# A change to a kernel

A Trainium2 kernel in Tile. Each change is traced through the code before it is run; then its result is given, and at the end why.

## The inputs

From the reference program:

~~~python
D_MODEL = 1024
BATCH = 1
SEQ = 128
DEPTH = 2
DEC_BATCH = 1
DEC_SEQ = 512
PAST_LEN = 128
GRID_W = 64
SC_WIDTH = D_MODEL // 2
SC_KERNEL = 3
N_HEADS = 8
QK_DIM = 64
V_DIM = 2 * QK_DIM
ATTN_WIDTH = N_HEADS * V_DIM
CF_WIDTH = D_MODEL // 2
CF_KERNEL = 31
D_FF = 4 * D_MODEL
N_BRANCH = 3
Q_BLOCK = 128
ROPE_BASE = 10000.0
EPS = 1e-6
IN_SIZES = (SC_WIDTH, SC_WIDTH, SC_WIDTH,
            N_HEADS * 2 * QK_DIM, N_HEADS * 2 * QK_DIM, ATTN_WIDTH,
            2 * CF_WIDTH, D_MODEL, D_MODEL, D_MODEL)
IN_COLS = 3 * SC_WIDTH + 2 * N_HEADS * 2 * QK_DIM + ATTN_WIDTH + 2 * CF_WIDTH + N_BRANCH * D_MODEL
kernel_name = "hybrid_diff_flow_gated_branches_step"
_drawn_inputs = setup_inputs
def setup_inputs(seed: int = 0) -> dict:
    key = jax.random.key(seed)
    ks = jax.random.split(key, 40)
    def nrm(i, shape, scale):
        return jax.random.normal(ks[i], shape, jnp.float32) * scale
    def gain(i, shape):
        return 1.0 + 0.05 * jax.random.normal(ks[i], shape, jnp.float32)
    D, L = D_MODEL, DEPTH
    return {
        "x_prompt": nrm(0, (BATCH, SEQ, D), 1.0),
        "x_sample": nrm(1, (DEC_BATCH, DEC_SEQ, D), 1.0),
        "cache_k": nrm(2, (DEC_BATCH, L, PAST_LEN, N_HEADS, 2, QK_DIM), 1.0),
        "cache_v": nrm(3, (DEC_BATCH, L, PAST_LEN, N_HEADS, V_DIM), 1.0),
        "c": nrm(4, (DEC_BATCH, D), 1.0),
        "c_ctx": nrm(5, (D,), 1.0),
        "w_mod": nrm(6, (L, D, 6 * D), 0.5 * D ** -0.5),
        "b_mod": nrm(7, (L, 6 * D), 0.02),
        "g_pre_mix": gain(8, (L, D)),
        "g_post_mix": gain(9, (L, D)),
        "g_pre_mlp": gain(10, (L, D)),
        "g_post_mlp": gain(11, (L, D)),
        "w_in": nrm(12, (L, D, IN_COLS), D ** -0.5),
        "sc_conv_w": nrm(13, (L, SC_KERNEL, SC_WIDTH), SC_KERNEL ** -0.5),
        "sc_w_out": nrm(14, (L, SC_WIDTH, D), SC_WIDTH ** -0.5),
        "lam_q1": nrm(15, (L, QK_DIM), 0.1),
        "lam_k1": nrm(16, (L, QK_DIM), 0.1),
        "lam_q2": nrm(17, (L, QK_DIM), 0.1),
        "lam_k2": nrm(18, (L, QK_DIM), 0.1),
        "subln_g": gain(19, (L, V_DIM)),
        "attn_w_out": nrm(20, (L, ATTN_WIDTH, D), ATTN_WIDTH ** -0.5),
        "cf_conv_w": nrm(21, (L, CF_KERNEL, CF_WIDTH), CF_KERNEL ** -0.5),
        "cf_conv_b": nrm(22, (L, CF_WIDTH), 0.02),
        "cf_ln_g": gain(23, (L, CF_WIDTH)),
        "cf_ln_b": nrm(24, (L, CF_WIDTH), 0.02),
        "cf_w_out": nrm(25, (L, CF_WIDTH, D), CF_WIDTH ** -0.5),
        "cf_b_out": nrm(26, (L, D), 0.02),
        "w_o": nrm(27, (L, D, D), D ** -0.5),
        "w_ff1": nrm(28, (L, D, D_FF), D ** -0.5),
        "w_ff2": nrm(29, (L, D_FF, D), D_FF ** -0.5),
    }
def setup_inputs(seed=0):
    import zlib
    import numpy as np
    out = dict(_drawn_inputs(seed))
    spreads = {}
    factors = {'g_post_mlp': 3.016,
     'lam_q1': 7.766,
     'lam_k1': 8.0,
     'lam_q2': 26.003,
     'lam_k2': 6.938,
     'subln_g': 24.623,
     'cf_conv_b': 8.0,
     'cf_ln_g': 27.529,
     'cf_ln_b': 64.0,
     'cf_b_out': 47.271,
     'g_post_mix': 2.789}
    for name, (base, spread) in spreads.items():
        noise = np.random.default_rng([zlib.crc32(name.encode()), seed]).standard_normal(out[name].shape)
        drawn = base * np.exp(spread * noise) if base else spread * noise
        out[name] = __import__('jax').numpy.asarray(drawn.astype(out[name].dtype))
    for name, factor in factors.items():
        out[name] = (out[name] * factor).astype(out[name].dtype)
    return out
~~~

## The kernel

This version passes the check below.

~~~python
import math
from contextlib import ExitStack
import numpy as np
import concourse.bass as bass
import concourse.tile as tile
from concourse import mybir
from concourse._compat import with_exitstack
from concourse.masks import make_identity
F32 = mybir.dt.float32
F32R = mybir.dt.float32r
AF = mybir.ActivationFunctionType
ALU = mybir.AluOpType
AX = mybir.AxisListType
P = 128
D = 1024
KD = D // P
DEPTH = 2
TC = 128
TL = 512
T = TC + TL
TH = T // 2
NH = 8
QK = 64
SCT = 4
CFT = 4
SC_K = 3
CF_K = 31
CHUNKS = (4, 8, 8, 8, 4)
GRID_W = 64
EPS = 1e-6
CH = 64
W_BG, W_CG, W_XI, W_Q, W_K, W_ZA, W_ZG, W_GA, W_GB, W_GC = 0, 4, 8, 12, 20, 28, 32, 36, 44, 52
NB_IN = 60
PARAMS = [
    ("g_pre_mix", KD), ("g_post_mix", KD), ("g_pre_mlp", KD), ("g_post_mlp", KD), ("b_mod", 6 * KD),
    ("sc_w", SCT * SC_K), ("cf_w", CFT * CF_K), ("cf_b", CFT), ("ln_g", CFT), ("ln_b", CFT),
    ("cf_b_out", KD), ("subln", 1), ("lam", 4 * QK),
]
OFF = {}
_o = 0
for _n, _s in PARAMS:
    OFF[_n] = (_o, _s)
    _o += _s
NPAR = _o
UW = 688
PAD = CF_K // 2
NU = 49
NW = 5
NRAW = 3
@with_exitstack
def trunk_kernel(ctx: ExitStack, tc: tile.TileContext, xT, crow, wmod, win, wv, wa, wc, wattn, wo, wff1, wff2,
                 par, ck, cv, rope, yT, nk, nv):
    nc = tc.nc
    cst = ctx.enter_context(tc.tile_pool(name="cst", bufs=1))
    lay = ctx.enter_context(tc.tile_pool(name="lay", bufs=2))
    wp = ctx.enter_context(tc.tile_pool(name="wp", bufs=1))
    up = ctx.enter_context(tc.tile_pool(name="up", bufs=1))
    sm = ctx.enter_context(tc.tile_pool(name="sm", bufs=1))
    psP = ctx.enter_context(tc.tile_pool(name="psP", bufs=3, space=bass.MemoryType.PSUM))
    psS = ctx.enter_context(tc.tile_pool(name="psS", bufs=2, space=bass.MemoryType.PSUM))
    dr = ctx.enter_context(tc.tile_pool(name="dr", bufs=1, space=bass.MemoryType.DRAM))
    uid = [0]
    def nm(s):
        uid[0] += 1
        return f"{s}_{uid[0]}"
    def U(dt=F32, w=T):
        return up.tile([P, UW], dt, tag="U", name=nm("u"), bufs=NU)[:, :w]
    def PP():
        return psP.tile([P, 2, 512], F32, tag="P", name=nm("pp"))
    def PS():
        return psS.tile([P, 512], F32, tag="S", name=nm("ps"))
    def f(ap):
        return ap.bitcast(F32)
    def two(ap):
        return ap.rearrange("p (a b) -> p a b", a=2)
    HALF = [(0, TH), (TH, T)]
    SEG = [[(0, TC, 0), (TC, TH, 1)], [(TH, T, 1)]]
    ident = cst.tile([P, P], F32, name="ident")
    make_identity(nc, ident)
    ones = cst.tile([P, P], F32, name="ones")
    nc.vector.memset(ones, 1.0)
    mhalf = cst.tile([P, 5], F32, name="mhalf")
    nc.vector.memset(mhalf, -0.5)
    rp = cst.tile([P, 2, TL], F32, name="rp")
    def raw_load(src):
        r = wp.tile([P, KD * P], F32, tag="raw", name=nm("raw"), bufs=NRAW)
        nc.sync.dma_start(r, src)
        return r
    def wblock(src, eng=None):
        r = raw_load(src)
        wh = wp.tile([P, KD * P], F32R, tag="wh", name=nm("wh"), bufs=NW)
        wl = wp.tile([P, KD * P], F32R, tag="wl", name=nm("wl"), bufs=NW)
        nc.scalar.copy(wh, r)
        (eng or nc.vector).tensor_sub(wl, r, f(wh))
        return wh, wl
    def gemm(outs, wb, rhs, ks, koff=0):
        wh, wl = wb
        n = len(ks)
        for i, k in enumerate(ks):
            hi, lo = rhs[k]
            s = slice((i + koff) * P, (i + koff + 1) * P)
            for o, a, b in outs:
                nc.tensor.matmul(o, wh[:, s], hi[:, a:b], start=(i == 0), stop=False)
            for o, a, b in outs:
                nc.tensor.matmul(o, wh[:, s], lo[:, a:b], start=False, stop=False)
            for o, a, b in outs:
                nc.tensor.matmul(o, wl[:, s], hi[:, a:b], start=False, stop=(i == n - 1))
    R8 = list(range(KD))
    R4 = R8[:4]
    def proj(wb, rhs, ks=R8, koff=0):
        pt = PP()
        gemm([(pt[:, i, :TH], *HALF[i]) for i in range(2)], wb, rhs, ks, koff)
        return pt[:, :, :TH]
    def proj_half(wb, rhs, hf, ks=R8, koff=0):
        pt = PS()
        gemm([(pt[:, :TH], *HALF[hf])], wb, rhs, ks, koff)
        return pt[:, :TH]
    def stat(s, c0, c1, inv_n, power, cuts=None, pos=None):
        n = c1 - c0
        ch = CH if n % P else P
        nch = n // ch
        ps = PS()
        for j in range(nch):
            o = c0 + j * ch
            o = o if pos is None else pos(o)
            nc.tensor.matmul(ps[:ch, j:j + 1], s[:, o:o + ch], ones[:, 0:1], start=True, stop=True)
        v = sm.tile([P, 5], F32, tag="st", name=nm("st"), bufs=4)[:ch, :nch]
        if power:
            nc.vector.tensor_scalar(v, ps[:ch, :nch], inv_n, EPS, op0=ALU.mult, op1=ALU.add)
            nc.gpsimd.tensor_tensor(v, v, mhalf[:ch, :nch], op=ALU.pow)
        else:
            nc.vector.tensor_scalar(v, ps[:ch, :nch], inv_n, None, op0=ALU.mult)
        dg = U()
        dv = dg[:ch, :n].rearrange("p (a b) -> p a b", b=ch)
        nc.vector.tensor_mul(dv, ident[:ch, None, :ch].to_broadcast([ch, nch, ch]),
                             v[:, :, None].to_broadcast([ch, nch, ch]))
        if n == TH:
            pb = PS()
            nc.tensor.matmul(pb[:, :TH], ones[:ch, :], dg[:ch, :TH], start=True, stop=True)
            return pb[:, :TH]
        pb = PP()
        cuts = cuts or HALF
        for i, (a, b) in enumerate(cuts):
            nc.tensor.matmul(pb[:, i, :b - a], ones[:ch, :], dg[:ch, a:b], start=True, stop=True)
        return pb if cuts is not HALF else pb[:, :, :TH]
    def sq_acc(acc, src, a, b, first):
        if first:
            nc.scalar.activation(acc[:, a:b], src, AF.Square)
        else:
            q = U()
            nc.scalar.activation(q[:, a:b], src, AF.Square)
            nc.gpsimd.tensor_add(acc[:, a:b], acc[:, a:b], q[:, a:b])
    def modulate(x, acc, G, B, h, hf):
        a, b = HALF[hf]
        pb = stat(acc, a, b, 1.0 / D, True)
        rs = U()
        nc.scalar.copy(rs[:, a:b], pb)
        for k in range(KD):
            t = U()
            for s, e, g in SEG[hf]:
                nc.vector.scalar_tensor_tensor(t[:, s:e], x[k][:, s:e], G[:, k, g:g + 1], rs[:, s:e],
                                               op0=ALU.mult, op1=ALU.mult)
                nc.scalar.activation(h[k][0][:, s:e], t[:, s:e], AF.Identity, bias=B[:, k, g:g + 1])
                nc.vector.scalar_tensor_tensor(h[k][1][:, s:e], t[:, s:e], B[:, k, g:g + 1], f(h[k][0])[:, s:e],
                                               op0=ALU.add, op1=ALU.subtract)
    def residual(xsrc, m, acc, E, hf, nacc):
        a, b = HALF[hf]
        xs = []
        for k in range(KD):
            xk = U()
            nc.sync.dma_start(xk[:, a:b], xsrc[k][:, a:b])
            xs.append(xk)
        pb = stat(acc, a, b, 1.0 / D, True)
        rs = U()
        nc.scalar.copy(rs[:, a:b], pb)
        for k in range(KD):
            for s, e, g in SEG[hf]:
                nc.vector.scalar_tensor_tensor(m[k][:, s:e], m[k][:, s:e], E[:, k, g:g + 1], rs[:, s:e],
                                               op0=ALU.mult, op1=ALU.mult)
            nc.vector.tensor_add(m[k][:, a:b], m[k][:, a:b], xs[k][:, a:b])
            if nacc is not None:
                sq_acc(nacc, m[k][:, a:b], a, b, k == 0)
    def hl():
        return U(F32R), U(F32R)
    def split(t, hi, lo, eng=None):
        nc.scalar.copy(hi, t)
        nc.vector.tensor_sub(lo, t, f(hi))
    def load_par(l):
        p = lay.tile([P, NPAR], F32, tag="par", name=nm("par"))
        nc.sync.dma_start(p, par[l])
        mod = lay.tile([P, 6 * KD, 2], F32, tag="mod", name=nm("mod"))
        der = lay.tile([P, 4, KD, 2], F32, tag="der", name=nm("der"))
        return p, mod, der
    def pr(p, name, shape=None):
        o, s = OFF[name]
        a = p[:, o:o + s]
        return a if shape is None else a.rearrange(shape[0], **shape[1])
    def cond():
        cb = [[U(w=D // 2) for _ in range(2)] for _ in range(2)]
        for g in range(2):
            for i in range(2):
                nc.sync.dma_start(cb[g][i], crow[:, g, i * D // 2:(i + 1) * D // 2])
                nc.scalar.activation(cb[g][i], cb[g][i], AF.Silu)
        return cb
    def modvec(l, st, j, cb):
        p, mod, der = st
        part = sm.tile([P, KD, 2, 2], F32, tag="part", name=nm("part"), bufs=2)
        for m in range(KD):
            r = raw_load(wmod[l, j * KD + m])
            for g in range(2):
                for i in range(2):
                    junk = U(w=D // 2)
                    nc.vector.tensor_tensor_reduce(out=junk, in0=r[:, i * D // 2:(i + 1) * D // 2], in1=cb[g][i],
                                                   op0=ALU.mult, op1=ALU.add, scale=1.0, scalar=0.0,
                                                   accum_out=part[:, m, g, i:i + 1])
        sl = mod[:, j * KD:(j + 1) * KD, :]
        o = OFF["b_mod"][0] + j * KD
        nc.vector.tensor_add(sl, part[:, :, :, 0], p[:, o:o + KD, None].to_broadcast([P, KD, 2]))
        nc.vector.tensor_add(sl, sl, part[:, :, :, 1])
        which = {1: (0, "g_pre_mix"), 2: (1, "g_post_mix"), 4: (2, "g_pre_mlp"), 5: (3, "g_post_mlp")}.get(j)
        if which is not None:
            i, gn = which
            g = pr(p, gn)[:, :, None].to_broadcast([P, KD, 2])
            if j in (1, 4):
                nc.vector.scalar_tensor_tensor(der[:, i], sl, 1.0, g, op0=ALU.add, op1=ALU.mult)
            else:
                nc.vector.tensor_mul(der[:, i], sl, g)
    st = [None, None]
    st[0] = load_par(0)
    x = [U() for _ in range(KD)]
    acc = U()
    for k in range(KD):
        nc.sync.dma_start(x[k], xT[k])
        sq_acc(acc, x[k], 0, T, k == 0)
    cb = cond()
    modvec(0, st[0], 1, cb)
    modvec(0, st[0], 0, cb)
    nc.sync.dma_start(rp, rope)
    h = [hl() for _ in range(KD)]
    for hf in range(2):
        modulate(x, acc, st[0][2][:, 0], st[0][1][:, 0:KD], h, hf)
    xsrc = xT
    for l in range(DEPTH):
        p, mod, der = st[l]
        lam_init = 0.8 - 0.6 * math.exp(-0.3 * l)
        def mt(i):
            return wblock(win[l, i])
        cw = pr(p, "cf_w", ("p (a b) -> p a b", dict(b=CF_K)))
        def pads(g):
            nc.gpsimd.memset(g[:, 0:PAD], 0.0)
            nc.gpsimd.memset(g[:, PAD + TC:2 * PAD + TC], 0.0)
            nc.gpsimd.memset(g[:, 2 * PAD + T:3 * PAD + T], 0.0)
        def pos(t):
            return t if t < TC else t + PAD
        ZW = T + PAD
        def conv(g, j):
            z = U(w=ZW)
            nc.scalar.activation(z, g[:, PAD:PAD + ZW], AF.Identity, bias=pr(p, "cf_b")[:, j:j + 1],
                                 scale=cw[:, j, PAD:PAD + 1])
            cz.append(z)
            for k in range(CF_K):
                if k != PAD:
                    nc.vector.scalar_tensor_tensor(z, g[:, k:k + ZW], cw[:, j, k:k + 1], z, op0=ALU.mult, op1=ALU.add)
                    yield
        cz = []
        gt = []
        wbs = [mt(i) for j in range(2) for i in (W_ZG + j, W_ZA + j)]
        for j in range(2):
            gt.append(U(w=UW))
            pads(gt[j])
        for hf in range(2):
            for j in range(2):
                pg = proj_half(wbs[2 * j], h, hf)
                pa = proj_half(wbs[2 * j + 1], h, hf)
                a = HALF[hf][0]
                for s, e, _ in SEG[hf]:
                    o = gt[j][:, PAD + pos(s):PAD + pos(s) + e - s]
                    nc.scalar.activation(o, pg[:, s - a:e - a], AF.Sigmoid)
                    nc.vector.tensor_mul(o, pa[:, s - a:e - a], o)
        def cgate(j):
            gt.append(U(w=UW))
            pads(gt[j])
            pg = proj(mt(W_ZG + j), h)
            pa = proj(mt(W_ZA + j), h)
            for i in range(2):
                a = HALF[i][0]
                for s, e, _ in SEG[i]:
                    o = gt[j][:, PAD + pos(s):PAD + pos(s) + e - s]
                    nc.scalar.activation(o, pg[:, i, s - a:e - a], AF.Sigmoid)
                    nc.vector.tensor_mul(o, pa[:, i, s - a:e - a], o)
        def taps():
            for j in range(CFT):
                yield from conv(gt[j], j)
        tap = taps()
        lv = pr(p, "lam", ("p (a b) -> p a b", dict(a=4)))
        ls = sm.tile([P, 4], F32, tag="lam", name=nm("lam"), bufs=2)
        for i in range(2):
            nc.vector.tensor_tensor_reduce(out=U(w=QK), in0=lv[:, 2 * i], in1=lv[:, 2 * i + 1], op0=ALU.mult,
                                           op1=ALU.add, scale=1.0, scalar=0.0, accum_out=ls[:, i:i + 1])
        nc.scalar.activation(ls[:, 0:2], ls[:, 0:2], AF.Exp)
        nc.vector.tensor_sub(ls[:, 2:3], ls[:, 1:2], ls[:, 0:1])
        nc.vector.tensor_scalar(ls[:, 3:4], ls[:, 2:3], lam_init, None, op0=ALU.subtract)
        nlam = ls[:, 3:4]
        gsub = sm.tile([P, 1], F32, tag="gsub", name=nm("gsub"), bufs=2)
        nc.vector.tensor_scalar(gsub, pr(p, "subln"), 1.0 - lam_init, None, op0=ALU.mult)
        WENG = nc.gpsimd
        def v_pair(pi):
            wbs = [wblock(wv[l, 2 * pi + i], WENG) for i in range(2)]
            vt = [hl() for _ in range(2)]
            vc = [sm.tile([P, 2, P], F32R, tag="vc", name=nm("vc"), bufs=4) for _ in range(2)]
            vo = sm.tile([P, 2 * P], F32, tag="vo", name=nm("vo"), bufs=2)
            cvt = sm.tile([P, 2 * P], F32, tag="cvt", name=nm("cvt"), bufs=2)
            nc.sync.dma_start(cvt, cv[l, :, 2 * pi * P:(2 * pi + 2) * P])
            for i in range(2):
                split(cvt[:, i * P:(i + 1) * P], vt[i][0][:, 0:P], vt[i][1][:, 0:P])
            for t0 in range(0, 5, 2):
                tts = [t for t in (t0, t0 + 1) if t < 5]
                pt = PP()
                for ti, tt in enumerate(tts):
                    o = pt[:, ti, :2 * P]
                    for k in range(KD):
                        wh, wl = wbs[k // 4]
                        s = slice((k % 4) * 2 * P, (k % 4 + 1) * 2 * P)
                        ts = slice(tt * P, (tt + 1) * P)
                        nc.tensor.matmul(o, h[k][0][:, ts], wh[:, s], start=(k == 0), stop=False)
                        nc.tensor.matmul(o, h[k][0][:, ts], wl[:, s], start=False, stop=False)
                        nc.tensor.matmul(o, h[k][1][:, ts], wh[:, s], start=False, stop=(k == KD - 1))
                for ti, tt in enumerate(tts):
                    if tt == 0:
                        nc.scalar.copy(vo, pt[:, ti, :2 * P])
                        nc.sync.dma_start(nv[l, :, 2 * pi * P:(2 * pi + 2) * P], vo)
                        for i in range(2):
                            split(vo[:, i * P:(i + 1) * P], vc[i][:, 0], vc[i][:, 1])
                lt = [t for t in tts if t > 0]
                i0 = lt[0] - t0
                for i in range(2):
                    src = pt[:, i0:i0 + len(lt), i * P:(i + 1) * P]
                    ds = [vt[i][c][:, lt[0] * P:(lt[-1] + 1) * P].rearrange("p (a b) -> p a b", b=P) for c in range(2)]
                    nc.scalar.copy(ds[0], src)
                    nc.vector.tensor_sub(ds[1], src, f(ds[0]))
            return vt, vc
        def qk_head(hd, isk):
            pt = proj(wblock(win[l, (W_K if isk else W_Q) + hd], WENG), h)
            r = U()
            if isk:
                nc.scalar.copy(two(r), pt)
            else:
                nc.scalar.activation(two(r), pt, AF.Copy, scale=QK ** -0.5)
            sw = U(w=TL)
            for q4 in range(4):
                o = q4 * 32
                i = (q4 ^ 1) * 32
                nc.sync.dma_start(sw[o:o + 32, :], r[i:i + 32, TC:])
            nc.gpsimd.tensor_mul(sw, sw, rp[:, 1])
            t = U(w=TL)
            nc.gpsimd.tensor_mul(t, r[:, TC:], rp[:, 0])
            nc.vector.tensor_add(t, t, sw)
            hi, lo = hl()
            if not isk:
                split(t, hi[:, :TL], lo[:, :TL])
                split(r[:, :TC], hi[:, TL:], lo[:, TL:])
                return [(hi, lo)]
            split(t, hi[:, TC:], lo[:, TC:])
            ckt = sm.tile([P, P], F32, tag="ckt", name=nm("ckt"), bufs=2)
            nc.sync.dma_start(ckt, ck[l, hd])
            split(ckt, hi[:, :TC], lo[:, :TC])
            nc.sync.dma_start(nk[l, hd], r[:, :TC])
            kc = sm.tile([P, 2, P], F32R, tag="kc", name=nm("kc"), bufs=2)
            split(r[:, :TC], kc[:, 0], kc[:, 1])
            return [(hi, lo), kc]
        def softmax(S, n, view):
            mx = sm.tile([P, 2], F32, tag="mx", name=nm("mx"), bufs=4)
            su = sm.tile([P, 2], F32, tag="su", name=nm("su"), bufs=4)
            pp = [U() for _ in range(2)]
            for c in range(2):
                nc.vector.tensor_reduce(mx[:, c:c + 1], S[c], axis=AX.XY if view else AX.X, op=ALU.max, negate=True)
                o = pp[c][:, :n]
                nc.scalar.activation(two(o) if view else o, S[c], AF.Exp, bias=mx[:, c:c + 1],
                                     accum_out=su[:, c:c + 1])
            nc.vector.reciprocal(su, su)
            nc.vector.tensor_mul(su[:, 1:2], su[:, 1:2], nlam)
            nc.gpsimd.tensor_scalar(pp[1][:, :n], pp[1][:, :n], su[:, 1:2], None, op0=ALU.mult)
            nc.vector.scalar_tensor_tensor(pp[0][:, :n], pp[0][:, :n], su[:, 0:1], pp[1][:, :n],
                                           op0=ALU.mult, op1=ALU.add)
            return pp[0]
        def three(out, A, B, start, stop):
            nc.tensor.matmul(out, A[0], B[0], start=start, stop=False)
            nc.tensor.matmul(out, A[0], B[1], start=False, stop=False)
            nc.tensor.matmul(out, A[1], B[0], start=False, stop=stop)
        def scores(qp, kp, qt):
            S = []
            qs = slice(qt * P, (qt + 1) * P)
            for c in range(2):
                pt = PP()
                r = slice(c * QK, (c + 1) * QK)
                for i in range(2):
                    ks = slice(i * TH, (i + 1) * TH)
                    three(pt[:, i, :TH], (qp[0][r, qs], qp[1][r, qs]), (kp[0][r, ks], kp[1][r, ks]), True, True)
                S.append(pt[:, :, :TH])
            return softmax(S, T, True)
        def ctx_scores(qp, kc):
            pt = PP()
            qs = slice(TL, T)
            for c in range(2):
                r = slice(c * QK, (c + 1) * QK)
                three(pt[:, c, :TC], (qp[0][r, qs], qp[1][r, qs]), (kc[r, 0], kc[r, 1]), True, True)
            return softmax([pt[:, c, :TC] for c in range(2)], TC, False)
        def values(aa, ac, v, vc):
            o = U()
            po = PS()
            for kt in range(5):
                ks = slice(kt * P, (kt + 1) * P)
                pa = PS()
                for qt in range(4):
                    nc.tensor.transpose(pa[:, qt * P:(qt + 1) * P], aa[qt][:, ks], ident)
                ah, al = hl()
                nc.scalar.copy(ah[:, :TL], pa)
                nc.vector.tensor_sub(al[:, :TL], pa, f(ah)[:, :TL])
                three(po, (v[0][:, ks], v[1][:, ks]), (ah[:, :TL], al[:, :TL]), kt == 0, kt == 4)
            nc.scalar.copy(o[:, TC:], po)
            pa = PS()
            nc.tensor.transpose(pa[:, :TC], ac[:, :TC], ident)
            ah, al = hl()
            nc.scalar.copy(ah[:, :TC], pa[:, :TC])
            nc.vector.tensor_sub(al[:, :TC], pa[:, :TC], f(ah)[:, :TC])
            po = PS()
            three(po[:, :TC], (vc[:, 0], vc[:, 1]), (ah[:, :TC], al[:, :TC]), True, True)
            nc.scalar.copy(o[:, :TC], po[:, :TC])
            return o
        def subln(o, dst):
            q = U()
            nc.scalar.activation(q, o, AF.Square)
            pb = stat(q, 0, T, 1.0 / P, True)
            nc.vector.scalar_tensor_tensor(two(o), two(o), gsub, pb, op0=ALU.mult, op1=ALU.mult)
            nc.sync.dma_start(dst, o)
        on = [dr.tile([P, T], F32, name=nm("on")) for _ in range(NH)]
        ntap = 0
        v = v_pair(0)
        k, kc = qk_head(0, True)
        (q,) = qk_head(0, False)
        for hd in range(NH):
            more = hd + 1 < NH
            aa = [scores(q, k, 0)]
            if more:
                k1, kc1 = qk_head(hd + 1, True)
            aa.append(scores(q, k, 1))
            aa.append(scores(q, k, 2))
            if more:
                (q1,) = qk_head(hd + 1, False)
            aa.append(scores(q, k, 3))
            ac = ctx_scores(q, kc)
            if hd % 2 == 1 and more:
                vn = v_pair((hd + 1) // 2)
            if hd in (2, 4):
                cgate(2 if hd == 2 else 3)
            o = values(aa, ac, v[0][hd % 2], v[1][hd % 2])
            for _ in range(15):
                next(tap, None)
            subln(o, on[hd])
            if more:
                q, k, kc = q1, k1, kc1
                if hd % 2 == 1:
                    v = vn
        for _ in tap:
            pass
        sw_ = pr(p, "sc_w", ("p (a b) -> p a b", dict(b=SC_K)))
        u = []
        for j in range(SCT):
            pc = proj(mt(W_CG + j), h)
            cg = U()
            nc.scalar.copy(two(cg), pc)
            px = proj(mt(W_XI + j), h)
            nc.vector.tensor_mul(two(cg), px, two(cg))
            y = U()
            nc.scalar.activation(y, cg, AF.Copy, scale=sw_[:, j, 1:2])
            for k in (0, 2):
                s = k - 1
                for b0, b1 in ((0, TC), (TC, T)):
                    o0, o1 = b0 + max(0, -s), b1 - max(0, s)
                    nc.vector.scalar_tensor_tensor(y[:, o0:o1], cg[:, o0 + s:o1 + s], sw_[:, j, k:k + 1], y[:, o0:o1],
                                                   op0=ALU.mult, op1=ALU.add)
            pb = proj(mt(W_BG + j), h)
            nc.vector.tensor_mul(two(y), pb, two(y))
            uh = hl()
            split(y, *uh)
            u.append(uh)
        if l == 0:
            cb = cond()
            for j in (2, 3, 4):
                modvec(l, st[l], j, cb)
        def merge(wsrc, gate, rhs, bias):
            res = []
            for d in range(KD):
                pg = proj(mt(gate + d), h)
                sg = U()
                nc.scalar.activation(two(sg), pg, AF.Sigmoid)
                if d % 2 == 0:
                    wb = wblock(wsrc[l, d // 2])
                py = proj(wb, rhs, R4, 4 * (d % 2))
                if bias is None:
                    nc.vector.tensor_mul(two(sg), py, two(sg))
                else:
                    nc.vector.scalar_tensor_tensor(two(sg), py, bias[:, d:d + 1], two(sg), op0=ALU.add, op1=ALU.mult)
                res.append(sg)
            return res
        mp = merge(wa, W_GA, u, None)
        s1 = U(w=ZW)
        nc.gpsimd.tensor_add(s1, cz[0], cz[1])
        s2 = U(w=ZW)
        nc.gpsimd.tensor_add(s2, cz[2], cz[3])
        nc.gpsimd.tensor_add(s1, s1, s2)
        pb = stat(s1, 0, T, 1.0 / (CFT * P), False, cuts=((0, TC), (TC, T)), pos=pos)
        acc = U()
        zc = []
        for j in range(CFT):
            t = U()
            nc.vector.tensor_sub(t[:, :TC], cz[j][:, :TC], pb[:, 0, :TC])
            nc.vector.tensor_sub(t[:, TC:], cz[j][:, TC + PAD:], pb[:, 1, :TL])
            sq_acc(acc, t, 0, T, j == 0)
            zc.append(t)
        cz = zc
        pb = stat(acc, 0, T, 1.0 / (CFT * P), True)
        z = []
        for j in range(CFT):
            nc.vector.tensor_mul(two(cz[j]), two(cz[j]), pb)
            nc.scalar.activation(cz[j], cz[j], AF.Silu, bias=pr(p, "ln_b")[:, j:j + 1], scale=pr(p, "ln_g")[:, j:j + 1])
            zh = hl()
            split(cz[j], *zh)
            z.append(zh)
        for d, g in enumerate(merge(wc, W_GC, z, pr(p, "cf_b_out"))):
            nc.gpsimd.tensor_add(mp[d], mp[d], g)
        o = []
        for hd in range(NH):
            r = U()
            nc.sync.dma_start(r, on[hd])
            oh = hl()
            split(r, *oh)
            o.append(oh)
        m = []
        for d in range(KD):
            pg = proj(mt(W_GB + d), h)
            sg = U()
            nc.scalar.activation(two(sg), pg, AF.Sigmoid)
            py = proj(wblock(wattn[l, d]), o)
            nc.vector.tensor_mul(two(sg), py, two(sg))
            nc.vector.tensor_add(sg, sg, mp[d])
            mh = hl()
            split(sg, *mh)
            m.append(mh)
        def tail(blk, rhs, ks, base, xsrc, E, need):
            acc = U()
            nacc = U() if need else None
            out = base if base is not None else [U() for _ in range(KD)]
            def done(d, hf, pt):
                a, b = HALF[hf]
                if base is None:
                    nc.scalar.copy(out[d][:, a:b], pt)
                else:
                    nc.vector.tensor_add(out[d][:, a:b], out[d][:, a:b], pt)
                sq_acc(acc, out[d][:, a:b], a, b, d == 0)
            def grp(ds):
                per = KD // len(ks)
                wbs = [wblock(blk(i)) for i in range(ds[0] // per, (ds[-1] + 1) // per)]
                return [(d, wbs[(d - ds[0]) // per], (d % per) * len(ks)) for d in ds]
            nfirst = 4 if len(ks) == KD else 8
            for d in range(0, KD - nfirst, KD // len(ks)):
                for d_, wb, ko in grp(list(range(d, d + KD // len(ks)))):
                    for hf in range(2):
                        done(d_, hf, proj_half(wb, rhs, hf, ks, ko))
            g = grp(list(range(KD - nfirst, KD)))
            for hf in range(2):
                for d, wb, ko in g:
                    done(d, hf, proj_half(wb, rhs, hf, ks, ko))
                residual(xsrc, out, acc, E, hf, nacc)
                yield hf, nacc, out
        h = [hl() for _ in range(KD)]
        xnew = [dr.tile([P, T], F32, name=nm("xs")) for _ in range(KD)]
        for hf, nacc, xt in tail(lambda d: wo[l, d], m, R8, None, xsrc, der[:, 1], True):
            a, b = HALF[hf]
            modulate(xt, nacc, der[:, 2], mod[:, 3 * KD:4 * KD], h, hf)
            for k in range(KD):
                nc.sync.dma_start(xnew[k][:, a:b], xt[k][:, a:b])
        xsrc = xnew
        if l + 1 < DEPTH:
            st[l + 1] = load_par(l + 1)
            cb = cond()
            modvec(l, st[l], 5, cb)
            for j in (1, 0, 2, 3, 4, 5):
                modvec(l + 1, st[l + 1], j, cb)
        ya = [None] * KD
        def relu2(src, dst, v, a, b):
            r = U()
            nc.scalar.activation(v(r[:, a:b]), src, AF.Relu)
            nc.scalar.activation(dst[0][:, a:b], r[:, a:b], AF.Square)
            nc.vector.tensor_mul(r[:, a:b], r[:, a:b], r[:, a:b])
            nc.vector.tensor_sub(dst[1][:, a:b], r[:, a:b], f(dst[0])[:, a:b])
        ff0, blk0 = 0, 0
        for cx, cn in enumerate(CHUNKS):
            ff = [hl() for _ in range(cn)]
            ks = list(range(cn))
            if cx == 0:
                wbs = [wblock(wff1[l, ff0 + i]) for i in range(cn)]
                for hf in range(2):
                    for i in range(cn):
                        relu2(proj_half(wbs[i], h, hf), ff[i], lambda ap: ap, *HALF[hf])
            else:
                for i in range(cn):
                    relu2(proj(wblock(wff1[l, ff0 + i]), h), ff[i], two, 0, T)
            ff0 += cn
            per = KD // cn
            if cx < len(CHUNKS) - 1:
                for d in range(KD):
                    if d % per == 0:
                        wb = wblock(wff2[l, blk0 + d // per])
                    py = proj(wb, ff, ks, (d % per) * cn)
                    if cx == 0:
                        ya[d] = U()
                        nc.scalar.copy(two(ya[d]), py)
                    else:
                        nc.vector.tensor_add(two(ya[d]), two(ya[d]), py)
                blk0 += KD // per
                continue
            last = l + 1 == DEPTH
            if not last:
                h = [hl() for _ in range(KD)]
                xnew = [dr.tile([P, T], F32, name=nm("xs")) for _ in range(KD)]
            for hf, nacc, xt in tail(lambda d: wff2[l, blk0 + d], ff, ks, ya, xsrc, der[:, 3], not last):
                a, b = HALF[hf]
                if not last:
                    modulate(xt, nacc, st[l + 1][2][:, 0], st[l + 1][1][:, 0:KD], h, hf)
                for k in range(KD):
                    nc.sync.dma_start((yT if last else xnew)[k][:, a:b], xt[k][:, a:b])
            xsrc = xnew
def _blocks(w):
    K, M = w.shape
    return w.reshape(K // P, P, M // P, P).transpose(2, 1, 0, 3).reshape(M // P, P, K)
def _pairs(w):
    b = _blocks(w)
    return b.reshape(-1, 2, P, b.shape[2]).transpose(0, 2, 1, 3).reshape(-1, P, 2 * b.shape[2])
_DPERM = np.concatenate([np.arange(0, 16), np.arange(32, 48), np.arange(16, 32), np.arange(48, 64)])
def _rope_tables():
    quarter = QK // 4
    inv = (10000.0 ** (-np.arange(quarter, dtype=np.float32) / quarter)).astype(np.float32)
    t = np.arange(TL)
    row = (t // GRID_W).astype(np.float32)
    col = (t % GRID_W).astype(np.float32)
    ang = np.concatenate([inv[:, None] * row[None], inv[:, None] * col[None]], 0).astype(np.float32)
    c = np.cos(ang).astype(np.float32)
    s = np.sin(ang).astype(np.float32)
    cos = np.concatenate([c, c, c, c], 0)
    sin = np.concatenate([-s, s, -s, s], 0)
    return np.ascontiguousarray(np.stack([cos, sin], 1))
def _layout(inp):
    a = {k: np.asarray(v) for k, v in inp.items()}
    L = DEPTH
    out = {}
    xall = np.concatenate([a["x_prompt"][0], a["x_sample"][0]], 0)
    out["xT"] = xall.T.reshape(KD, P, T)
    out["crow"] = np.broadcast_to(np.stack([a["c_ctx"], a["c"][0]])[None], (P, 2, D))
    out["wmod"] = a["w_mod"].transpose(0, 2, 1).reshape(L, 6 * KD, P, D)
    win, wv = [], []
    for l in range(L):
        w = a["w_in"][l]
        qp = (np.arange(2 * NH)[:, None] * QK + _DPERM[None]).reshape(-1)
        cols = np.concatenate([np.arange(0, 1536), 1536 + qp, 2560 + qp, np.arange(4608, 8704)])
        win.append(_blocks(w[:, cols]))
        v = w[:, 3584:4608].reshape(2, 4, P, 4, 2 * P)
        wv.append(v.transpose(3, 0, 2, 1, 4).reshape(8, P, D))
    out["win"] = np.stack(win)
    out["wv"] = np.stack(wv)
    out["wa"] = np.stack([_pairs(a["sc_w_out"][l]) for l in range(L)])
    out["wc"] = np.stack([_pairs(a["cf_w_out"][l]) for l in range(L)])
    out["wattn"] = np.stack([_blocks(a["attn_w_out"][l]) for l in range(L)])
    out["wo"] = np.stack([_blocks(a["w_o"][l]) for l in range(L)])
    out["wff1"] = np.stack([_blocks(a["w_ff1"][l]) for l in range(L)])
    ff2 = []
    for l in range(L):
        k0, bl = 0, []
        for n in CHUNKS:
            w = a["w_ff2"][l][k0 * P:(k0 + n) * P]
            bl.append(_blocks(w) if n == KD else _pairs(w))
            k0 += n
        ff2.append(np.concatenate(bl))
    out["wff2"] = np.stack(ff2)
    def col(v):
        return v.reshape(-1, P).T
    pars = []
    for l in range(L):
        d = {
            "g_pre_mix": col(a["g_pre_mix"][l]), "g_post_mix": col(a["g_post_mix"][l]),
            "g_pre_mlp": col(a["g_pre_mlp"][l]), "g_post_mlp": col(a["g_post_mlp"][l]), "b_mod": col(a["b_mod"][l]),
            "sc_w": a["sc_conv_w"][l].reshape(SC_K, SCT, P).transpose(2, 1, 0).reshape(P, -1),
            "cf_w": a["cf_conv_w"][l].reshape(CF_K, CFT, P).transpose(2, 1, 0).reshape(P, -1),
            "cf_b": col(a["cf_conv_b"][l]), "ln_g": col(a["cf_ln_g"][l]), "ln_b": col(a["cf_ln_b"][l]),
            "cf_b_out": col(a["cf_b_out"][l]), "subln": col(a["subln_g"][l]),
            "lam": np.broadcast_to(np.concatenate([a["lam_q1"][l], a["lam_k1"][l], a["lam_q2"][l], a["lam_k2"][l]])[None],
                                   (P, 4 * QK)),
        }
        pars.append(np.concatenate([d[n] for n, _ in PARAMS], 1))
    out["par"] = np.stack(pars)
    out["ck"] = a["cache_k"][0].transpose(0, 2, 3, 4, 1)[:, :, :, _DPERM].reshape(L, NH, P, P)
    out["cv"] = a["cache_v"][0].reshape(L, P, D)
    out["rope"] = _rope_tables()
    return {k: np.ascontiguousarray(v) for k, v in out.items()}
_INS = ["xT", "crow", "wmod", "win", "wv", "wa", "wc", "wattn", "wo", "wff1", "wff2", "par", "ck", "cv", "rope"]
_OUTS = [(KD, P, T), (DEPTH, NH, P, P), (DEPTH, P, D)]
def kernel(**inputs):
    import concourse.bacc as _bacc
    from concourse.bass_utils import run_bass_kernel_spmd as _run
    lay = _layout(inputs)
    nc = _bacc.Bacc("TRN2", target_bir_lowering=False, num_devices=1)
    arrays, args = {}, []
    for name in _INS:
        arrays[f"in_{name}_dram"] = lay[name]
        args.append(nc.dram_tensor(f"in_{name}_dram", lay[name].shape, mybir.dt.from_np(lay[name].dtype),
                                   kind="ExternalInput").ap())
    for i, shape in enumerate(_OUTS):
        args.append(nc.dram_tensor(f"out_{i}_dram", shape, F32, kind="ExternalOutput").ap())
    with tile.TileContext(nc) as tc:
        trunk_kernel(tc, *args)
    r = _run(nc, [arrays], core_ids=[0]).results[0]
    y = np.asarray(r["out_0_dram"]).reshape(D, T).T
    nk = np.asarray(r["out_1_dram"]).reshape(DEPTH, NH, 2, QK, TC)
    nk = nk[:, :, :, np.argsort(_DPERM)].transpose(0, 4, 1, 2, 3)
    nv = np.asarray(r["out_2_dram"]).reshape(DEPTH, TC, NH, P)
    return (np.ascontiguousarray(y[:TC])[None], np.ascontiguousarray(y[TC:])[None],
            np.ascontiguousarray(nk)[None], np.ascontiguousarray(nv)[None])
~~~

## The check

Each version is built for the chip and then run in the instruction-level simulator with its race detector on. The run must end, and the outputs must be finite and agree with the reference within bounds. A version can fail by a data race, a semaphore race, a deadlock, NaN or inf, wrong values, a read of memory that it has not written, or a refusal by the build. The simulator fills memory that was never written with NaN and refuses most reads of bytes that still belong to an earlier tile. Tile gives a tile its slot at its first write; tiles of one tag take their slots in the order in which the code first writes them, while other ready work may be reordered; a deadlock over slots is found when the kernel is built.

## Change 1, to the kernel above

~~~diff
--- before.py
+++ after.py
@@ -47,18 +47,311 @@
 NU = 49
 NW = 5
 NRAW = 3
+LOOK = 40
+class Buf:
+    def __init__(self, pool, tag, shape, dt, name, bufs):
+        self.pool, self.tag, self.shape, self.dt, self.name, self.bufs = pool, tag, shape, dt, name, bufs
+        self.writes, self.reads = [], []
+        self.first = self.last = None
+        self.ap = None
+    def real(self):
+        if self.ap is None:
+            kw = {} if self.tag is None else dict(tag=self.tag, bufs=self.bufs)
+            self.ap = self.pool.tile(self.shape, self.dt, name=self.name, **kw)
+        return self.ap
+class View:
+    def __init__(self, buf, el, steps=()):
+        self.buf, self.el, self.steps = buf, el, steps
+    @property
+    def shape(self):
+        return self.el.shape
+    def __getitem__(self, k):
+        return View(self.buf, self.el[k], self.steps + (lambda a: a[k],))
+    def rearrange(self, pattern, **kw):
+        if pattern.split("->")[0].strip() != "p (a b)":
+            raise ValueError(pattern)
+        n = self.el.shape[1]
+        a = kw["a"] if "a" in kw else n // kw["b"]
+        return View(self.buf, self.el.reshape(self.el.shape[0], a, n // a),
+                    self.steps + (lambda x: x.rearrange(pattern, **kw),))
+    def bitcast(self, dt):
+        return View(self.buf, self.el, self.steps + (lambda x: x.bitcast(dt),))
+    def to_broadcast(self, shape):
+        return View(self.buf, np.broadcast_to(self.el, shape), self.steps + (lambda x: x.to_broadcast(shape),))
+    def real(self):
+        a = self.buf.real()
+        for s in self.steps:
+            a = s(a)
+        return a
+    def region(self):
+        w = int(np.prod(self.buf.shape[1:]))
+        e = self.el
+        g = 1 if w <= 512 else 16
+        cols = 0
+        for c in set(((e[0] % w) // g).reshape(-1).tolist()):
+            cols |= 1 << c
+        return cols, int(e.flat[0]) // w, int(e.flat[-1]) // w
+class Pool:
+    def __init__(self, pool, bufs=None, psum=False):
+        self.pool, self.bufs, self.psum = pool, bufs, psum
+    def tile(self, shape, dt, tag=None, name=None, bufs=None):
+        b = Buf(self.pool, tag, list(shape), dt, name, bufs or self.bufs)
+        b.psum = self.psum
+        return View(b, np.arange(int(np.prod(shape)), dtype=np.int32).reshape(shape))
+class Op:
+    __slots__ = ("i", "eng", "calls", "dur", "deps", "users", "new", "free", "prio", "left", "ready", "start", "end", "acts")
+class Engine:
+    def __init__(self, rec, name):
+        self.rec, self.name = rec, name
+    def __getattr__(self, method):
+        return lambda *a, **k: self.rec.add(self.name, method, a, k)
+SETS = {"Exp": "exp", "Sigmoid": "sigmoid", "Silu": "silu"}
+SEM = 0.08
+class Recorder:
+    def __init__(self, nc):
+        self.nc = nc
+        self.ops = []
+        self.group = None
+        self.late = 0
+        for e in ("tensor", "vector", "scalar", "gpsimd", "sync"):
+            setattr(self, e, Engine(self, e))
+    def cost(self, eng, method, outs, ins, kw, args):
+        def n(v):
+            return int(np.prod(v.shape[1:]))
+        psum = any(v.buf.psum for v in outs + ins)
+        m = max(n(v) for v in outs[:1] + ins)
+        if eng == "tensor":
+            c = max(n(outs[0]), 64) / 2400
+            if method == "matmul" and ins[0].buf.dt == F32:
+                c *= 4
+            return c
+        if eng == "vector":
+            if method == "reciprocal":
+                return 0.065 + m / 120
+            if not psum and method in ("tensor_copy", "tensor_scalar"):
+                return 0.065 + m / 1920
+            if method == "tensor_tensor_reduce":
+                return 0.13 + m / 960
+            return 0.067 + m / 960
+        if eng == "scalar":
+            c = (0.053 if psum else 0.095) + m / 1200
+            return c + 0.19 if "accum_out" in kw else c
+        if eng == "gpsimd":
+            if kw.get("op") == ALU.pow:
+                return 0.1 + m * 0.2
+            if method == "memset":
+                return 0.1 + m / 900
+            return 0.155 + m * 2.1e-3
+        return 0.06
+    def add(self, eng, method, args, kw):
+        vs = [("out", args[0])] if args and isinstance(args[0], View) else []
+        if "out" in kw and isinstance(kw["out"], View):
+            vs.append(("out", kw["out"]))
+        if isinstance(kw.get("accum_out"), View):
+            vs.append(("out", kw["accum_out"]))
+        rest = list(args if "out" in kw else args[1:]) + [v for k, v in kw.items() if k not in ("out", "accum_out")]
+        outs = [v for _, v in vs]
+        ins = [v for v in rest if isinstance(v, View)]
+        nbytes = 0
+        if eng == "sync":
+            sz = (outs + ins)[0].shape
+            nbytes = 4 * int(np.prod(sz))
+        dur = self.cost(eng, method, outs, ins, kw, args)
+        op = self.group
+        if op is None:
+            op = self.new(eng)
+        op.calls.append((method, args, kw))
+        op.dur += dur
+        if nbytes:
+            op.acts = ("dma", nbytes)
+        if eng == "scalar":
+            fn = [a.name for a in rest if isinstance(a, AF)]
+            op.acts = SETS.get(fn[0]) if fn else None
+        for v in ins:
+            self.access(op, v, False)
+        for v in outs:
+            self.access(op, v, True)
+        return op
+    def new(self, eng):
+        op = Op()
+        op.i, op.eng, op.calls, op.dur, op.deps, op.users = len(self.ops), eng, [], 0.0, set(), []
+        op.new, op.free, op.acts, op.prio = [], [], None, len(self.ops) + self.late
+        self.ops.append(op)
+        return op
+    def begin(self):
+        self.group = self.new("tensor")
+    def done(self):
+        self.group = None
+    def access(self, op, v, write):
+        b = v.buf
+        cols, p0, p1 = v.region()
+        def hit(r):
+            return r[0] & cols and r[1] <= p1 and p0 <= r[2] and r[3] is not op
+        for r in b.writes:
+            if hit(r):
+                op.deps.add(r[3])
+        if write:
+            for r in b.reads:
+                if hit(r):
+                    op.deps.add(r[3])
+            def over(r):
+                return r[0] & ~cols == 0 and p0 <= r[1] and r[2] <= p1
+            b.writes = [r for r in b.writes if not over(r)]
+            b.reads = [r for r in b.reads if not over(r)]
+            b.writes.append((cols, p0, p1, op))
+        else:
+            b.reads.append((cols, p0, p1, op))
+        if b.tag is not None:
+            if b.first is None:
+                b.first = op
+                op.new.append(b)
+            b.last = op
+    def schedule(self):
+        import heapq
+        ops = self.ops
+        order = {}
+        bufs = [b for op in ops for b in op.new]
+        for b in bufs:
+            q = order.setdefault(b.tag, [])
+            b.rank = len(q)
+            q.append(b)
+            b.got = False
+            b.users = 0
+        touch = {}
+        for op in ops:
+            op.users, op.left = [], len(op.deps)
+        for op in ops:
+            for d in op.deps:
+                d.users.append(op)
+        for op in ops:
+            for _, a, k in op.calls:
+                for v in list(a) + list(k.values()):
+                    if isinstance(v, View) and v.buf.tag is not None:
+                        touch.setdefault(v.buf, set()).add(op)
+        uses = {}
+        for b, s in touch.items():
+            b.users = len(s)
+            b.end = 0.0
+            for op in s:
+                uses.setdefault(op, []).append(b)
+        free = {t: [0.0] * q[0].bufs for t, q in order.items()}
+        head = {t: 0 for t in order}
+        clock = {e: 0.0 for e in ("tensor", "vector", "scalar", "gpsimd", "sync")}
+        table = [None]
+        dma = [0.0]
+        pend = {e: [] for e in clock}
+        for op in ops:
+            op.ready = 0.0
+            if not op.left:
+                heapq.heappush(pend[op.eng], (op.prio, op.i, op))
+        seq = []
+        def slot_time(op):
+            t = 0.0
+            need = {}
+            for b in op.new:
+                need.setdefault(b.tag, []).append(b)
+            for tag, bs in need.items():
+                q = order[tag]
+                last = max(b.rank for b in bs)
+                h = head[tag]
+                while h < len(q) and q[h].got:
+                    h += 1
+                head[tag] = h
+                k = sum(1 for r in range(h, last + 1) if not q[r].got)
+                fr = free[tag]
+                if len(fr) < k:
+                    return None
+                t = max(t, sorted(fr)[k - 1])
+            return t
+        n = len(ops)
+        while len(seq) < n:
+            best = None
+            for e, hp in pend.items():
+                if not hp:
+                    continue
+                c = clock[e]
+                pick, start = None, 1e18
+                looked = 0
+                for pr, i, op in heapq.nsmallest(LOOK, hp):
+                    t = max(c, op.ready)
+                    if t >= start:
+                        continue
+                    if op.new:
+                        s = slot_time(op)
+                        if s is None:
+                            continue
+                        t = max(t, s)
+                    if t < start - 1e-9:
+                        pick, start = op, t
+                        if t <= c:
+                            break
+                if pick is not None and (best is None or start < best[0]):
+                    best = (start, pick)
+            if best is None:
+                raise RuntimeError("no operation can go: pools too small")
+            start, op = best
+            e = op.eng
+            hp = pend[e]
+            hp.remove((op.prio, op.i, op))
+            heapq.heapify(hp)
+            dur = op.dur
+            if e == "scalar" and op.acts is not None and op.acts != table[0]:
+                dur += 1.3
+                table[0] = op.acts
+            op.start = start
+            clock[e] = start + dur
+            if e == "sync":
+                d0 = max(start + dur + 0.5, dma[0])
+                dma[0] = d0 + op.acts[1] / 340e3
+                op.end = dma[0] + 1.6
+            else:
+                op.end = start + dur + (0.17 if e == "tensor" else 0.0)
+            for b in op.new:
+                b.got = True
+                fr = free[b.tag]
+                fr.sort()
+                k = max(j for j, t in enumerate(fr) if t <= start + 1e-9)
+                fr.pop(k)
+            for b in uses.get(op, ()):
+                b.users -= 1
+                b.end = max(b.end, op.end)
+                if not b.users:
+                    free[b.tag].append(b.end + SEM)
+            seq.append(op)
+            for u in op.users:
+                u.left -= 1
+                lat = op.end if u.eng != e or e == "sync" else clock[e]
+                u.ready = max(u.ready, lat + (SEM if u.eng != e else 0.0))
+                if not u.left:
+                    heapq.heappush(pend[u.eng], (u.prio, u.i, u))
+        self.time = max(clock.values())
+        seq.sort(key=lambda o: o.start)
+        return seq
+    def emit(self):
+        def r(v):
+            return v.real() if isinstance(v, View) else v
+        for op in self.schedule():
+            eng = getattr(self.nc, op.eng)
+            for m, a, k in op.calls:
+                getattr(eng, m)(*[r(v) for v in a], **{x: r(v) for x, v in k.items()})
 @with_exitstack
 def trunk_kernel(ctx: ExitStack, tc: tile.TileContext, xT, crow, wmod, win, wv, wa, wc, wattn, wo, wff1, wff2,
                  par, ck, cv, rope, yT, nk, nv):
-    nc = tc.nc
-    cst = ctx.enter_context(tc.tile_pool(name="cst", bufs=1))
-    lay = ctx.enter_context(tc.tile_pool(name="lay", bufs=2))
-    wp = ctx.enter_context(tc.tile_pool(name="wp", bufs=1))
-    up = ctx.enter_context(tc.tile_pool(name="up", bufs=1))
-    sm = ctx.enter_context(tc.tile_pool(name="sm", bufs=1))
-    psP = ctx.enter_context(tc.tile_pool(name="psP", bufs=3, space=bass.MemoryType.PSUM))
-    psS = ctx.enter_context(tc.tile_pool(name="psS", bufs=2, space=bass.MemoryType.PSUM))
-    dr = ctx.enter_context(tc.tile_pool(name="dr", bufs=1, space=bass.MemoryType.DRAM))
+    rcst = ctx.enter_context(tc.tile_pool(name="cst", bufs=1))
+    ident_ = rcst.tile([P, P], F32, name="ident")
+    make_identity(tc.nc, ident_)
+    nc = Recorder(tc.nc)
+    def pool(name, bufs=1, psum=False):
+        kw = dict(space=bass.MemoryType.PSUM) if psum else {}
+        return Pool(ctx.enter_context(tc.tile_pool(name=name, bufs=bufs, **kw)), bufs, psum)
+    cst = Pool(rcst)
+    lay = pool("lay", 2)
+    wp = pool("wp")
+    up = pool("up")
+    sm = pool("sm")
+    psP = pool("psP", 3, True)
+    psS = pool("psS", 2, True)
+    dr = Pool(ctx.enter_context(tc.tile_pool(name="dr", bufs=1, space=bass.MemoryType.DRAM)))
     uid = [0]
     def nm(s):
         uid[0] += 1
@@ -76,7 +369,7 @@
     HALF = [(0, TH), (TH, T)]
     SEG = [[(0, TC, 0), (TC, TH, 1)], [(TH, T, 1)]]
     ident = cst.tile([P, P], F32, name="ident")
-    make_identity(nc, ident)
+    ident.buf.ap = ident_
     ones = cst.tile([P, P], F32, name="ones")
     nc.vector.memset(ones, 1.0)
     mhalf = cst.tile([P, 5], F32, name="mhalf")
@@ -99,12 +392,14 @@
         for i, k in enumerate(ks):
             hi, lo = rhs[k]
             s = slice((i + koff) * P, (i + koff + 1) * P)
+            nc.begin()
             for o, a, b in outs:
                 nc.tensor.matmul(o, wh[:, s], hi[:, a:b], start=(i == 0), stop=False)
             for o, a, b in outs:
                 nc.tensor.matmul(o, wh[:, s], lo[:, a:b], start=False, stop=False)
             for o, a, b in outs:
                 nc.tensor.matmul(o, wl[:, s], hi[:, a:b], start=False, stop=(i == n - 1))
+            nc.done()
     R8 = list(range(KD))
     R4 = R8[:4]
     def proj(wb, rhs, ks=R8, koff=0):
@@ -631,6 +926,10 @@
                 for k in range(KD):
                     nc.sync.dma_start((yT if last else xnew)[k][:, a:b], xt[k][:, a:b])
             xsrc = xnew
+    with tc.manual_schedule():
+        nc.emit()
+    global LAST
+    LAST = nc
 def _blocks(w):
     K, M = w.shape
     return w.reshape(K // P, P, M // P, P).transpose(2, 1, 0, 3).reshape(M // P, P, K)
~~~

### Trace

1. The hunks in order.
   - Hunk 1 adds `LOOK`, the symbolic classes `Buf`, `View`, `Pool`, `Op` and `Engine`, and `Recorder` with its dependence lists, timing model, slot model and `emit`.
   - Hunk 1 also makes `nc` a `Recorder` and wraps the pools. Sizes stay: `U` 49, `wh`/`wl` 5, `raw` 3, PSUM 3×2+2 banks. `make_identity` runs first, on `tc.nc`.
   - Hunk 2 binds `ident.buf.ap` to the real tile.
   - Hunk 3 makes each k-step of `gemm` one `Op`.
   - Hunk 4 emits everything under `tc.manual_schedule()`.

2. Operands: does a view replay the same access pattern? `View.__getitem__` stores `lambda a: a[k]` with `k` a parameter, so nothing binds late. `rearrange` accepts only `p (a b)`; `two`, `cw`, `lv`, `sw_`, `dv` and the `vt` view all use that form. `ident[:ch, None, :ch].to_broadcast([ch, nch, ch])` works on the numpy shadow: (64,1,64) to (64,5,64) for n=320, and (128,5,128) for n=640. `f(h[k][0])[:, s:e]` replays a slice, then a bitcast, then a slice. Engines and operands are those the body wrote.

3. Argument roles: is a write or read lost? `tensor_tensor_reduce(out=junk, in0=..., accum_out=...)` has empty `args`; `out` and `accum_out` go to `outs`, and the other keywords to `rest`. `bias=` and `scale=` views land in `ins`. For `dma_start(nk[l, hd], r[:, :TC])`, `args[0]` is a plain AP, so `outs` is empty and `ins` holds `r`. External inputs are only read, and each output region is stored once, so leaving them untracked costs no order. `on` and `xnew` go through `dr`, hence are tracked.

4. Regions: can coarse columns lose an order? `g = 1 if w <= 512 else 16`; a `U` tile has w=688 and so 43 mask bits. HALF 0 covers 0..319, bits 0..19; HALF 1 starts at 320, bit 20. The `pads` memset 0:15 and the gate write at column 15 share bit 0 and are merely ordered. `over` drops records the new mask covers, but the dropping writer took a dependence on each of them beforehand through the same `hit`. A later reader depends on that writer and therefore on the dropped ones. For `sw[o:o+32, :]` the partition bounds are 0..31 for q4=0 and 96..127 for q4=3, while the read of `r` uses 32..63 and 64..95. Order survives the coarsening.

5. PSUM accumulation: can reordering clear another group's bits? The Trainium skill's PSUM page says a first matmul clears bits over its whole bank for the quadrants written.
   - `proj` puts its halves in `pt[:, 0]` and `pt[:, 1]`, separate 2 KiB banks. Within a bank, successive k groups overlap as writes, so the start=True group stays first.
   - `values` keeps `po` in its own bank; kt=0 to 4 chain by overlapping writes.
   - `v_pair` and `ctx_scores` use one bank per group.
   - `stat` writes up to 5 columns of one bank in any order, but each is one complete start-and-stop matmul, and clearing bits leaves data.
   - The four transposes into `pa` do not accumulate.
   No two open groups share a bank.

6. Emission order: does `seq.sort(key=lambda o: o.start)` respect dependences? A user's `ready` is at least the producer's `end` or its engine's advanced clock, and every `dur` is positive. A consumer thus has a strictly later start. Per engine, `clock[e]` only grows. A commit with an earlier start on another engine cannot pass its producer. The list is a topological order.

7. Slots: may an emitted tile take a slot before its old users appear? A slot returns only when `b.users` is 0, at `b.end + SEM`; the taker pops a time no greater than its start. All old users start before that, so they are emitted earlier. `touch` counts distinct ops, matching the one decrement per op through `uses`. `real()` calls `pool.tile` inside the op that first writes the tile, so tile calls and first writes agree. The Tile notes allocate slots from a free pool, so long-lived `h` tiles do not bind later ones by rotation.

8. Can the scheduler get stuck at `raise RuntimeError`? Take the lowest-index op not yet placed. Its producers are placed, and it heads its engine's heap, so `LOOK = 40` does not hide it. `slot_time` lets rank r go only if slots exist for every ungranted lower rank too; overtaking always leaves one for this op. What remains is whether plain code order fits each pool.
   - `U` while the last d is processed for `m` (d=7): at the gate projection, h 16 + o 16 + m 14 + mp 1 = 47. After the gate projection h is dead, so `mh` fits.
   - d=6: 16+16+12+2+1=47, and `mh` brings 49 at most, with mp[6] already consumed.
   - Head 3 at `values`: h 16, conv 4, v and vn 8, k1/q1 4, aa/ac 5, o and ah/al 3, so 40.
   - `modulate` in the wo tail, hf=0: m 16, h 16, out 8, acc/nacc 2, rs and t 2, so 44.
   - A middle FFN chunk: h 16 + ff 16 + ya 8 + temporaries.
   - `wh`/`wl`: at most 4 held by `wbs`, against 5.
   - `S`: `pg` and `pa`, or `po` and `pa`, so 2.
   - `P`: two score tiles, against 3.
   Each fits, so the exception is not reached.

9. Untagged tiles: does calling `self.pool.tile(..., name=...)` from one line merge `ones`, `mhalf` and `rp` in a bufs=1 pool? The passing kernel made eight simultaneously live `on` tiles from one expression, each with its own `name=`, though in `dr`, a DRAM pool. Unique names likely separate tiles in `cst`; `ones`, `mhalf` and `rp` carry their own.

10. Never-written reads and engine clashes: `mhalf`, `ones` and `rp` are recorded writes, so readers follow them; `ident` is written before any emission. `manual_schedule` itself is not printed, but the Tile notes derive semaphores and same-bank order from the traced instructions, and all those edges point forward in the emitted order. `WENG` is an `Engine`, truthy in `eng or nc.vector`, since `bool` ignores instance `__getattr__`.

11. Forecast: no fault found. The riskiest new access is a `U` tile's first write into a slot whose readers may sit on other engines. It is closed by `free[b.tag].append(b.end + SEM)` together with the sort by start. The residue is the unseen body of `manual_schedule`. The version is expected to pass.

Verdict before the run: it passes the check (chance of passing: 83 in 100).

### Result

The version deadlocked.

~~~text
DeadlockException: Deadlock detected!
Tile u_224_1230 (needed by I-1231, InstActivation from kernel.py::336) is waiting for a slot of tag 'U' of pool 'up' (bufs=49); all of that tag's slots are held by u_106_423, u_107_430, u_108_428, u_109_436, u_110_434, u_111_445, u_112_467, u_113_471, u_114_473, u_115_480, u_116_499, u_117_508, u_118_510, u_119_517, u_120_533, u_121_541, u_160_87, u_161_100, u_188_378, u_189_405, u_190_519, u_191_673, u_206_214, u_207_413, u_217_1096, u_218_1114, u_223_1202, u_2271_133, u_2272_144, u_230_1181, u_231_1179, u_232_220, u_233_678, u_2547_149, u_2724_152, u_308_525, u_309_682, u_400_718, u_401_726, [cut]
Tile pp_242_1216 (needed by I-1217, InstMatmult from kernel.py::336) is waiting for a slot of tag 'P' of pool 'psP' (bufs=3); all of that tag's slots are held by pp_220_1175, pp_236_1196, pp_237_1210.
If the tiles on a line above must be live at the same time, raise bufs= for their tag or give some of them another tag.
  line 1018, in kernel: with tile.TileContext(nc) as tc:
~~~

## Trying a fix

`u_224` (second exponential of head 0's first `scores`) lacks a `U` slot; the printed holders are cut. Holder `u_232` is head 1's key `hi`, first written at 220, yet its recorded first writer reads `t`, `u_231`, first written at 1179. So `split(ckt, ...)` ran first: its columns are disjoint from `split(t, ...)`, giving no dependence. `Recorder.access` attaches the tile only to the recorded first op (`op.new.append(b)`), so the other writer occupies a real slot that `slot_time` never granted. The later memsets in `pads` can escape likewise, likely `u_2271` and `u_2272`. `pp_242` waits behind `pp_220`, which that exponential reads. Every access must follow the granting op; one edge in `access` serves all tags, whereas reordering `qk_head` would leave `pads`.

~~~diff
--- before.py
+++ after.py
@@ -206,4 +206,6 @@
                 b.first = op
                 op.new.append(b)
+            elif b.first is not op:
+                op.deps.add(b.first)
             b.last = op
     def schedule(self):
~~~

Each tagged tile's first emitted write is now the op that was granted its slot, so modelled and real occupancy agree at 49 `U` slots. The added edges run only from lower to higher op index, so no cycle arises, and no tile or byte is added. Recorded-order pool needs stay those of the passing kernel. The remaining risk is a fault in PSUM or `manual_schedule` that the deadlock hid. Chance of passing: 82 in 100.

The patched version passed the check.

The pass confirms that the added edges suffice: each later access to a tagged tile now waits for the op that was charged its slot. The patched version was not run on a chip. The patch cures the fault but adds more order than needed: disjoint parts of a tile can no longer be written before its recorded first write, so `split(ckt, ...)` loses its earlier start. It is therefore too strong that every access must follow the granting op: `schedule`, where slots are charged, is another place to mend, by charging whichever write is placed first.

## Why change 1 failed

The rule that decides the case is the checker's, printed under "The check": a tile gets its slot at its first write, which here means the first in the emitted order. The model charged the first write in recorded order, and nothing bound the two when the parts were disjoint. Before the change no second slot model existed; Tile alone assigned slots, and the tiles of one tag were first written in code order.

On a chip. The build stops while the instructions are being ordered, so no program exists and nothing reaches a chip.

The trace in hindsight. Step 7 failed at "the taker pops a time no greater than its start": an op with an empty `op.new` can take a real slot and pop nothing. Its sentence "`real()` calls `pool.tile` inside the op that first writes the tile, so tile calls and first writes agree" is true, but nothing checked that this op was the one charged.

Step 8's conclusion holds, since the build stopped with Tile's `DeadlockException` and not at `raise RuntimeError`, but it counts only the slots of the model. "`slot_time` lets rank r go only if slots exist for every ungranted lower rank too" binds ops with a non-empty `op.new`; the others bypass it. Its `U` totals describe code order, not the order emitted by the failing version. Step 11 repeated the error of step 7: "It is closed by `free[b.tag].append(b.end + SEM)` together with the sort by start" is false for a first write that pops no slot.

Step 4 came close: it saw the first memset and the gate write at column 15 ordered by a shared bit, but did not ask about the other two memsets. Following `PAD + TC:2 * PAD + TC` in `pads` would have shown an empty `deps`, and so a layer 1 write ready at time zero. The patched version gives that memset a dependence on the first one.

To carry over. When a change adds its own instruction reordering with a slot model, check that a slot is charged at whichever write is scheduled first, especially for tiles whose separate regions are written by mutually independent ops.
